# A change to a kernel

A Trainium2 kernel in raw Bass. Each change is traced through the code before it is run; then its result is given, and at the end why.

## The inputs

From the reference program:

~~~python
D_MODEL = 1024
BATCH = 1
SEQ = 512
DEPTH = 2
CHUNK = 64
N_MEM = 256
RMS_EPS = 1e-6
S5_WIDTH = D_MODEL // 2
S5_GROUP = 16
S5_GROUPS = S5_WIDTH // S5_GROUP
S5_STATE = 64
S5_DT_MIN = 0.001
S5_DT_MAX = 0.1
GDN_HEAD_DIM = 128
GDN_WIDTH = D_MODEL // 2
GDN_HEADS = GDN_WIDTH // GDN_HEAD_DIM
GDN_CONV = 4
GDN_DT_MIN = 0.001
GDN_DT_MAX = 0.1
AB_IN = S5_WIDTH + 4 * GDN_WIDTH + 2 * GDN_HEADS
CA_HEADS = 16
CA_HEAD_DIM = D_MODEL // CA_HEADS
CA_LEFT_CHUNKS = 8
CA_BAND = (CA_LEFT_CHUNKS + 1) * CHUNK
MAX_REL_DIST = 128
XA_HEADS = 4
XA_HEAD_DIM = D_MODEL // XA_HEADS
FFN_HIDDEN = -(-8 * D_MODEL // (3 * 256)) * 256
N_EVEN = (DEPTH + 1) // 2
N_ODD = DEPTH // 2
kernel_name = "hybrid_s5_deltanet_chunkattn_encoder"
F32 = jnp.float32
~~~

The reference program's inputs, by name, type and shape:

~~~text
x: float32 [1, 512, 1024]
mem: float32 [1, 256, 1024]
ab_norm_g: float32 [1, 1024]
ab_w_in: float32 [1, 1024, 2568]
ab_w_out: float32 [1, 1024, 1024]
s5_a_re: float32 [1, 32, 64]
s5_a_im: float32 [1, 32, 64]
s5_log_dt: float32 [1, 32]
s5_b_re: float32 [1, 32, 64, 16]
s5_b_im: float32 [1, 32, 64, 16]
s5_c_re: float32 [1, 32, 16, 64]
s5_c_im: float32 [1, 32, 16, 64]
s5_d: float32 [1, 32, 16]
s5_w_glu: float32 [1, 512, 512]
s5_b_glu: float32 [1, 512]
gdn_conv_w: float32 [1, 4, 1536]
gdn_a_log: float32 [1, 4]
gdn_dt_bias: float32 [1, 4]
gdn_out_norm_g: float32 [1, 128]
c_norm_g: float32 [1, 1024]
c_w_qkv: float32 [1, 1024, 3072]
c_w_out: float32 [1, 1024, 1024]
c_q_norm_g: float32 [1, 64]
c_k_norm_g: float32 [1, 64]
c_rel_bias: float32 [1, 16, 257]
mem_norm_g: float32 [1024]
xa_norm_g: float32 [2, 1024]
xa_w_q: float32 [2, 1024, 1024]
xa_w_kv: float32 [2, 1024, 2048]
xa_w_out: float32 [2, 1024, 1024]
xa_q_norm_g: float32 [2, 256]
xa_k_norm_g: float32 [2, 256]
f_norm_g: float32 [2, 1024]
f_w_gate: float32 [2, 1024, 2816]
f_w_up: float32 [2, 1024, 2816]
f_w_down: float32 [2, 2816, 1024]
~~~

## The kernel

This version passes the check below. Parts that the changes do not touch are left out, as marked.

~~~python
from contextlib import ExitStack
import concourse.bass as bass
from concourse import mybir
F32 = mybir.dt.float32
F32R = mybir.dt.float32r
ALU = mybir.AluOpType
ACT = mybir.ActivationFunctionType
AX = mybir.AxisListType.X
P = 128
D = 1024
SEQ = 512
N_MEM = 256
DEPTH = 2
KT = D // P
TT = SEQ // P
MT = N_MEM // P
# ... lines 17 to 26 left out
GH = 4
GD = 128
# ... lines 29 to 33 left out
FH = -(-8 * D // (3 * 256)) * 256
FT = FH // P
REL = 128
BAND_W = SEQ
BAND_E = BAND_W + P - 1
# ... lines 39 to 48 left out
N_PAR = _at
# ... lines 50 to 55 left out
def build_program(nc, A, upto=99, dump=None):
    ctx = ExitStack()
    with ctx:
# ... lines 59 to 66 left out
        memT = tensor_at("memT", N_PAR, F32, KT, N_MEM)
        SB0 = N_PAR + KT * N_MEM
        sb = tensor_at("sb", SB0, F32, TOP - SB0)
        ps = ctx.enter_context(nc.psum_tensor("ps", [P, 8, 512], F32))
        sems = {}
        PER_LAYER = {
            "kv_sq": 8, "kv_rt": 1, "kv_v": 4, "kv_kTa": 4, "kv_k": 4, "kv_kTv": 4, "kv_turned": 8,
            "xq_sq": 16, "xq_rt": 2, "xq_qTa": 4, "xq_q": 8, "xq_qTv": 4, "xq_turned": 8,
            "xa_s": 4, "xa_exp": 16, "xa_max": 4, "xa_p": 4, "xa_tr": 8, "xa_pTa": 4, "xa_pTv": 4,
            "xa_o": 8, "xa_oa": 8, "xa_ov": 8,
# ... lines 77 to 92 stand in the diff
            head, _, tail = name.partition("_")
            for what, tags in SERIES.items():
                if head in tags and in_series(what, tail, head) is not None:
                    return f"{what}_{tail}", sum(in_series(what, tail, t) or 0 for t in tags[:tags.index(head)])
            if head[-1].isdigit() and f"{head[:-1]}_{tail}" in PER_LAYER:
                base_name = f"{head[:-1]}_{tail}"
                return base_name, int(head[-1]) * PER_LAYER[base_name]
            return name, 0
        def sem(name):
            name = named(name)[0]
            if name not in sems:
                sems[name] = ctx.enter_context(nc.semaphore(name))
            return sems[name]
# ... lines 106 to 131 left out
        slots = [fixed(4096), fixed(4096)]
        ss2 = fixed(2, TT)
        nrm = fixed(2, TT)
        rinv = fixed(TT)
        spare = fixed(2)
        warm = fixed(1)
        rms_m = fixed(3, MT)
        top = TOP
        base = -(-fixed.at // 8) * 8
        def pcol(name, i=0):
            return par[:, PAR[name][0] + i:PAR[name][0] + i + 1]
        def pcols(name):
            return par[:, PAR[name][0]:PAR[name][0] + PAR[name][1]]
        def ccol(name):
            return con[:, CON[name]:CON[name] + P]
        ident = ccol("ident")
# ... lines 148 to 150 left out
        def full(slot, nk=KT, n=512):
# ... lines 152 to 159 left out
        AB_PIECES = len(panels)
# ... lines 161 to 181 left out
        PIECE0 = len(panels)
# ... lines 183 to 186 left out
            add_pieces(f"cao{i}", A["c_w_out"], 512 * i)
        add_xa_ffn(1)
        where = {name: n for n, (name, _) in enumerate(panels)}
# ... lines 190 to 202 stand in the diff
        raw_all = tensor_at("raw", slots_at, F32, 2, PIECE)
        raw = [raw_all[:, s, :] for s in range(2)]
        w_hi = rounded("w_hi", slots_at + 2 * PIECE, 2, PIECE)
        w_lo_late = rounded("w_lo", base + 8192, 2, PIECE)
        w_lo_ab = rounded("w_lo_ab", arena + 7680, 2, PIECE)
        def w_lo(n):
# ... lines 209 to 215 stand in the diff
                a.wait_ge(panel_used, n - 1 if n < PIECE0 else max(n - 1, PIECE0))
            a.activation(w_hi[:, n % 2, :], raw[n % 2], ACT.Copy).then_inc(sem("w_hi"), 1)
        def piece_lo(v, n):
            v.wait_ge(sem("w_hi"), nth(n) + 1)
            v.tensor_tensor(w_lo(n)[:, n % 2, :], raw[n % 2], w_hi[:, n % 2, :].bitcast(F32), ALU.subtract).then_inc(sem("w_lo"), 1)
        split = {"a": 0, "v": 0}
        def upto(name, ahead=0):
            return min(where[name] + ahead, len(panels) - 1) + 1
        def pieces_hi(a, name, ahead=0):
            for n in range(split["a"], upto(name, ahead)):
                if not AB_PIECES <= n < PIECE0:
                    piece_hi(a, n)
            split["a"] = upto(name, ahead)
        def pieces_lo(v, name, ahead=0):
            for n in range(split["v"], upto(name, ahead)):
                if not AB_PIECES <= n < PIECE0:
                    piece_lo(v, n)
            split["v"] = upto(name, ahead)
# ... lines 234 to 243 left out
        def bc(ap, axis, n):
            v = ap.unsqueeze(axis)
            shape = list(v.shape)
            shape[axis] = n
            return v.broadcast_to(shape)
        count = {}
        def after(name, n):
            return n + named(name)[1]
        def link(eng, ins, name):
            ins.then_inc(sem(name), 1)
# ... lines 254 to 313 stand in the diff
            count[name] = count.get(name, 0) + 1
            a.wait_ge(sem("act_warm"), count[name])
        def squares_act(a, t, x, junk, dst, ready=None, ahead=None):
            for half in range(2):
                if ahead is not None:
                    pieces_hi(a, ahead, half)
                if half == 1:
                    sqrt_table(a)
                for i in range(x.shape[1]):
                    if ready is not None:
                        a.wait_ge(sem(ready), after(ready, half * x.shape[1] + i + 1))
                    n = half * x.shape[1] + i
                    if n >= 2:
                        a.wait_ge(sem(f"{t}_sq"), after(f"{t}_sq", n - 1))
# ... lines 328 to 335 stand in the diff
            for kh in range(2):
                w = take_split(pe, f"{name}_{kh}", 4)
                for i in range(tiles):
                    if kh == 0 and bank_free is not None:
                        bank_free(i)
                    for k in range(4):
                        kk = 4 * kh + k
                        if i == 0 and ready is not None:
                            ready(kk)
                        ins = product(pe, ps[:, bank + i, :], of(srcT, kk, slice(i * P, (i + 1) * P)), of(w, k), kk == 0, kk == KT - 1)
                    if i == tiles - 1:
                        ins.then_inc(panel_used, 1)
                    elif kh == 1:
                        ins.then_inc(sem(f"{t}_mm"), 1)
        def rows_wait(eng, t, name, tiles, j, i):
            if i < tiles - 1:
                eng.wait_ge(sem(f"{t}_mm"), after(f"{t}_mm", j * (tiles - 1) + i + 1))
            else:
                eng.wait_ge(panel_used, where[f"{name}_1"] + 1)
        def outproj_pe(pe, t, names, srcT, ready):
            for half, name in enumerate(names):
                w = full(take(pe, name))
                for i in range(TT):
# ... lines 359 to 365 left out
                    else:
                        ins.then_inc(panel_used, 1)
# ... lines 368 to 370 left out
        def outproj_dve(v, t, names, x):
            for half in range(2):
                if t != "mo":
                    pieces_lo(v, f"{names[1]}_1", half)
                for i in range(TT):
# ... lines 376 to 379 left out
                    else:
                        v.wait_ge(panel_used, where[names[half]] + 1)
# ... lines 382 to 389 left out
        hT0 = (rounded("h0_hi", hT_at, KT, SEQ), rounded("h0_lo", arena + 7680 + 4096, KT, SEQ))
        x = reg(hT_at, TT, D)
        assert arena == mix.at
        x0 = reg(base, TT, D)
        h0 = x0
# ... lines 395 to 441 left out
                    pe.wait_ge(sem("conv"), n - 7)
# ... lines 443 to 459 left out
            link(v, v.tensor_scalar(y, b, pcol("conv", 3 * 12 + n), None, ALU.mult), "dve_step")
            for s in (1, 2, 3):
                ins = v.scalar_tensor_tensor(y[:, s:SEQ], b[:, 0:SEQ - s], pcol("conv", (3 - s) * 12 + n),
                                             y[:, s:SEQ], ALU.mult, ALU.add)
# ... lines 464 to 466 left out
                    ins.then_inc(sem("conv"), 1)
        def silu_act(a, n):
            a.wait_ge(sem("conv"), n + 1)
# ... lines 470 to 476 left out
                              ps[:, n % 8, :].rearrange("p (c l) -> p c l", l=8), ACT.Copy).then_inc(sem("u_s"), 1)
# ... lines 478 to 502 left out
        def s5_params_pool(g):
# ... lines 504 to 510 left out
            src = sm["th"]
            for c in PI_PARTS:
                link(g, g.tensor_scalar(sm["t"], sm["n"], c, None, ALU.mult), ch)
                link(g, g.tensor_tensor(sm["r"], src, sm["t"], ALU.subtract), ch)
                src = sm["r"]
# ... lines 516 to 542 left out
            g.wait_ge(sem("bc_in"), 16)
# ... lines 544 to 579 left out
            link(v, v.tensor_tensor(V_re, cr, vr, ALU.mult), "dve_step")
            link(v, v.tensor_tensor(t1, ci, vi, ALU.mult), "dve_step")
# ... lines 582 to 588 left out
                v.tensor_copy(pad[:, :, r, r * S5_CH:(r + 1) * S5_CH], c8[:, :, r, :]).then_inc(sem("s5_pad"), 1)
# ... lines 590 to 592 left out
        def s5_g_dve(v, n):
# ... lines 594 to 597 left out
            gs = slice(8 * n, 8 * n + 8)
# ... lines 599 to 603 left out
            link(v, v.tensor_tensor(t, hi, bc(B2[:, gs, :], 2, 8), ALU.mult), "dve_step")
# ... lines 605 to 619 left out
                    pe.wait_ge(sem("s5_pad"), after("s5_pad", 8))
# ... lines 621 to 635 left out
            pe.wait_ge(sem("u_s"), 4)
# ... lines 637 to 651 left out
            sp.wait_ge(sem("u_s"), 4)
# ... lines 653 to 658 left out
                             u_dram[:, :, l * S5_C:(l + 1) * S5_C].rearrange("g c n -> c g n")).then_inc(sem("u_in"), 16)
# ... lines 660 to 662 left out
            pe.wait_ge(sem("u_in"), 16 * 8)
# ... lines 664 to 713 left out
        def s5_y_evac(eng, b):
            dst = yS[0:S5_C].rearrange("p i (g two c) -> p i g two c", two=2, c=S5_CH)[:, :, 4 * (b % 4):4 * (b % 4) + 4, b // 4, :]
# ... lines 716 to 719 left out
                a.activation(*s5_y_evac(a, b), ACT.Copy).then_inc(sem("y_a"), 1)
# ... lines 721 to 723 left out
                v.tensor_copy(*s5_y_evac(v, b)).then_inc(sem("y_v"), 1)
        def s5_back_pe(pe):
            for f in range(4):
                pe.wait_ge(sem(("y_a", "y_v")[f % 2]), after(("y_a", "y_v")[f % 2], 3 + f // 2))
# ... lines 728 to 764 left out
        k_bg, v_b, k_t = gd(TT, GH, GD), gd(TT, GH, GD), gd(TT, GH, GD)
        q_gT = gd(TT, GH, P)
        A_T, QK_T = gd(TT, GH, P), gd(TT, GH, P)
        U_m, T_m, Y_m, A_l = gd(TT, GH, P), gd(TT, GH, P), gd(TT, GH, P), gd(TT, GH, P)
        g_bc = gd(GH, P)
        state = gd(GH, GD)
        w_c = gd(2, GH * GD)
        gs = {n: gd(TT, GH) for n in "z az e1 l1 sp g eb beta gc tail gamma ss_o r_o".split()}
# ... lines 773 to 776 left out
        co = {n: gd(GH) for n in "q qg k kb kbg kt".split()}
# ... lines 778 to 781 left out
        def logits_dve(v):
            v.wait_ge(sem("logit_mm"), 1)
            b = ps[:, 7, 0:TT * 16].rearrange("p (i a n) -> p i a n", i=TT, a=2)
            link(v, v.tensor_copy(logits, b[:, :, 0, :]), "dve_step")
            v.tensor_tensor(logits, logits, b[:, :, 1, :], ALU.add).then_inc(sem("logit"), 1)
# ... lines 787 to 793 left out
            link(v, v.scalar_tensor_tensor(gs["sp"], gs["z"], 0.0, gs["l1"], ALU.max, ALU.add), ch)
            link(v, v.tensor_tensor(gs["sp"], gs["sp"], bc(ea, 1, TT), ALU.mult), ch)
# ... lines 796 to 800 left out
            link(v, v.tensor_tensor(gs["tail"].rearrange("p a b -> p (a b)"), ps[:, 7, 16:32],
                                    gs["gc"].rearrange("p a b -> p (a b)"), ALU.subtract), "gcum")
        def gates_act(a):
            a.wait_ge(sem("gate_in"), 1)
            link(a, a.activation(gs["e1"], gs["az"], ACT.Exp, scale=-1.0), "act_step")
            a.activation(gs["l1"], gs["e1"], ACT.Ln, bias=pcol("one")).then_inc(sem("gate_fn"), 1)
            a.activation(gs["eb"], lg[:, :, GH:2 * GH], ACT.Exp, scale=-1.0).then_inc(sem("gate_fn"), 1)
            a.activation(ea, pcols("a_log"), ACT.Exp).then_inc(sem("gate_fn"), 1)
            a.wait_ge(sem("gcum"), 1)
            a.activation(gs["gamma"], gs["gc"], ACT.Exp).then_inc(sem("decays"), 1)
            a.activation(gs["tail"], gs["tail"], ACT.Exp).then_inc(sem("decays"), 1)
            a.activation(dec.rearrange("p a b -> p (a b)"), ps[:, 7, 32:64], ACT.Exp).then_inc(sem("decays"), 1)
        def gates_pe(pe):
# ... lines 814 to 816 left out
            for n, m in enumerate(("inc", "same", "first", "second")):
                ins = pe.matmul(ps[:, 7, 16 * n:16 * n + 16], ccol(m), g, start=True, stop=True)
            ins.then_inc(sem("gcum_mm"), 1)
        def gdn_turn_pe(pe, i):
            if i == 0:
# ... lines 822 to 834 stand in the diff
                pe.wait_ge(sem("g_at"), 2 * i)
            for n, src in enumerate((q_n, k_n, k_b, q_g)):
                for h in range(GH):
                    ins = pe.transpose(ps[:, 3 + n, h * P:(h + 1) * P], src[:, h, :], ident)
                ins.then_inc(sem("g_back"), 1)
        def gdn_prod_pe(pe, i):
# ... lines 841 to 847 left out
            pe.wait_ge(sem("g_bc"), i + 1)
            for h in range(GH):
                ins = pe.matmul(ps[:, 4, h * P:(h + 1) * P], g_bc[:, h, :], ccol("inc"), start=True, stop=True)
            ins.then_inc(sem("g_row"), 1)
        def gdn_tok_act(a, i):
            for n in range(2):
                a.wait_ge(sem("g_tr"), 3 * i + n + 1)
                if i > 0:
                    a.wait_ge(sem("g_ss"), 2 * i - 1 + n)
# ... lines 857 to 862 stand in the diff
            for n, dst in enumerate((q_nT, k_nT, k_bT, q_gT[:, i, :, :])):
                a.wait_ge(sem("g_back"), 4 * i + n + 1)
                a.activation(dst, ps[:, 3 + n, :].rearrange("p (a b) -> p a b", a=GH), ACT.Copy).then_inc(sem("g_ft"), 1)
# ... lines 866 to 868 left out
        def gdn_tok_dve(v, i):
# ... lines 870 to 877 left out
            link(v, v.tensor_scalar(co["q"], rq[:, 0, :], GD ** -0.5, None, ALU.mult), ch)
            link(v, v.tensor_tensor(co["qg"], co["q"], gs["gamma"][:, i, :], ALU.mult), ch)
            link(v, v.tensor_tensor(co["kb"], rq[:, 1, :], gs["beta"][:, i, :], ALU.mult), ch)
            link(v, v.tensor_tensor(co["kbg"], co["kb"], gs["gamma"][:, i, :], ALU.mult), ch)
            link(v, v.tensor_tensor(co["kt"], rq[:, 1, :], gs["tail"][:, i, :], ALU.mult), ch)
# ... lines 883 to 893 stand in the diff
                v.scalar_tensor_tensor(dec_m[:, h, :], ps[:, 4, h * P:(h + 1) * P], gs["gc"][:, i, h:h + 1],
                                            ccol("neg"), ALU.subtract, ALU.add).then_inc(sem("g_diff"), 1)
# ... lines 896 to 905 stand in the diff
                    if l == 0:
                        g.wait_ge(sem("g_u"), TT)
                    else:
                        g.wait_ge(sem("sv_y"), (l - 1) * TT + i + 1)
                    g.tensor_tensor(A_l[:, i], A_T[:, i], bc(ccol(f"m{l + 2}"), 1, GH), ALU.mult).then_inc(sem("sv_mask"), 1)
        def solve_pe(pe):
            for i in range(TT):
                pe.wait_ge(sem("g_u"), TT)
                if i >= 2:
                    pe.wait_ge(sem("sv_t0"), i - 1)
                for h in range(GH):
                    ins = pe.transpose(ps[:, i % 2, h * P:(h + 1) * P], U_m[:, i, h, :], ident)
# ... lines 918 to 927 left out
                        pe.wait_ge(sem("sv_yc"), n - 1)
# ... lines 929 to 933 left out
                    pe.wait_ge(sem("sv_yc"), n + 1)
# ... lines 935 to 946 left out
        def solve_act(a):
            for i in range(TT):
                a.wait_ge(sem("sv_tr"), i + 1)
                a.activation(flat3(T_m[:, i]), ps[:, i % 2, :], ACT.Copy).then_inc(sem("sv_t0"), 1)
            for n in range(LEVELS * TT):
# ... lines 952 to 954 left out
                a.activation(flat3(Y_m[:, n % TT]), ps[:, n % 2, :], ACT.Copy).then_inc(sem("sv_yc"), 1)
        def solve_dve(v):
            for n in range(LEVELS * TT):
# ... lines 958 to 961 left out
                v.tensor_tensor(flat3(U_m[:, i]), flat3(U_m[:, i]), ps[:, 2 + n % 3, :], ALU.subtract).then_inc(sem("sv_u"), 1)
                if n < (LEVELS - 1) * TT:
# ... lines 964 to 969 stand in the diff
                ins.then_inc(sem("uw"), 1)
                for h in range(GH):
                    ins = pe.matmul(ps[:, 2 * i + 1, h * P:(h + 1) * P], k_bg[:, i, h, :], U_m[:, i, h, :], start=True, stop=True)
                ins.then_inc(sem("uw"), 1)
        def uw_act(a):
            for i in range(TT):
                a.wait_ge(sem("uw"), 2 * i + 1)
                a.activation(flat3(u_n[:, i]), ps[:, 2 * i, :], ACT.Copy).then_inc(sem("u_c"), 1)
        def uw_dve(v):
            v.memset(state, 0.0).then_inc(sem("s_new"), 1)
            for i in range(TT):
                v.wait_ge(sem("uw"), 2 * i + 2)
# ... lines 982 to 1005 left out
        def rec_dve(v):
            for c in range(NCH):
# ... lines 1008 to 1013 left out
                v.tensor_tensor(w_c[r, c % 2, :], flat3(u_n[r, i]), ps[r, c % 2, :], ALU.subtract).then_inc(sem("r_w"), 1)
# ... lines 1015 to 1024 left out
        def gout_act(a):
# ... lines 1026 to 1029 left out
            a.activation(gs["r_o"], gs["ss_o"], ACT.Sqrt, bias=pcol("eps"), scale=1.0 / GD).then_inc(sem("go_rt"), 1)
        def gout_dve(v):
            for i in range(TT):
                v.wait_ge(sem("go_sq"), i + 1)
                v.tensor_reduce(gs["ss_o"][:, i, :], A_l[:, i], AX, ALU.add).then_inc(sem("go_ss"), 1)
            v.wait_ge(sem("go_rt"), 1)
            link(v, v.reciprocal(gs["r_o"], gs["r_o"]), "dve_step")
            for i in range(TT):
                v.tensor_tensor(o_t[:, i], o_t[:, i], bc(gs["r_o"][:, i, :], 2, GD), ALU.mult).then_inc(sem("go_n"), 1)
            for h in range(GH):
                v.wait_ge(sem("go_tr"), h + 1)
                v.scalar_tensor_tensor(catT[:, 4 + h, :], ps[:, 4 + h, :], pcol("gdn_g"), gateT[:, h, :], ALU.mult, ALU.mult).then_inc(sem("gdn_done"), 1)
# ... lines 1042 to 1048 left out
        def xres_sp(sp):
            sp.wait_ge(sem("g_at"), 2 * TT)
            sp.wait_ge(sem("g_row"), TT)
# ... lines 1052 to 1054 left out
        hT = (rounded("h_hi", low.at, KT, SEQ), rounded("h_lo", low.at + 4096, KT, SEQ))
        oT = hT
        high_a = high(4096)
# ... lines 1058 to 1061 left out
        high_f = high(4096)
        at_b, at_c, at_d, at_e, at_f = (arena + 4096 * n for n in range(1, 6))
        rows = lambda v, n=TT: v[:, 0:n * D].rearrange("p (i n) -> p i n", i=n)
        feat = lambda v: v.rearrange("p (k n) -> p k n", k=KT)
        h_rows = rows(high_a)
        q_rows = h_rows
        qT = feat(high_b)
        mem_T = (rounded("mem_hi", at_b, KT, N_MEM), rounded("mem_lo", at_b + 2048, KT, N_MEM))
        xk_rows = rows(reg(at_c, 2048), MT)
        sq_junk = reg(at_c + 2048, 1024)
        xk_T = reg(at_d, KT, N_MEM)
# ... lines 1073 to 1097 stand in the diff
            t = f"kv{l}"
            for j in range(2):
                pieces_hi(a, f"kv{l}{j}_1", 2)
                for i in range(MT):
# ... lines 1102 to 1110 left out
            a.activation(kr, kss, ACT.Sqrt, bias=pcol("eps"), scale=1.0 / XD).then_inc(sem(f"{t}_rt"), 1)
            pieces_hi(a, f"kv{l}3_1")
            for i in range(MT):
                kv_wait(a, l, 2, i)
                a.activation(xv[:, i, 0:512], ps[:, 4 + i, :], ACT.Copy).then_inc(sem(f"{t}_v"), 1)
            pieces_hi(a, f"kv{l}3_1", 1)
            for i in range(MT):
                kv_wait(a, l, 3, i)
                a.activation(xv[:, i, 512:1024], ps[:, 6 + i, :], ACT.Copy).then_inc(sem(f"{t}_v"), 1)
            for k in range(0, KT, 2):
                a.wait_ge(sem(f"{t}_turned"), after(f"{t}_turned", k + 1))
                a.activation(xk_T[:, k, :], ps[:, k, 0:N_MEM], ACT.Copy, scale=pcol(f"xk_g{l}", 0)).then_inc(sem(f"{t}_kTa"), 1)
        def kv_dve(v, l):
# ... lines 1124 to 1127 left out
            for j in range(2):
                for i in range(MT):
                    v.tensor_tensor(xk_rows[:, i, j * 512:(j + 1) * 512].rearrange("p (h n) -> p h n", h=2),
                                         ps[:, 2 * j + i, :].rearrange("p (h n) -> p h n", h=2),
                                         bc(kr[:, i, 2 * j:2 * j + 2], 2, XD), ALU.mult).then_inc(sem(f"{t}_k"), 1)
            pieces_lo(v, f"kv{l}3_1", 1)
            for k in range(1, KT, 2):
                v.wait_ge(sem(f"{t}_turned"), after(f"{t}_turned", k + 1))
                v.tensor_scalar(xk_T[:, k, :], ps[:, k, 0:N_MEM], pcol(f"xk_g{l}", 1), None, ALU.mult).then_inc(sem(f"{t}_kTv"), 1)
        def kv_turn_pe(pe, l):
# ... lines 1138 to 1140 left out
            for k in range(KT):
                for i in range(MT):
                    ins = pe.transpose(ps[:, k, i * P:(i + 1) * P], xk_rows[:, i, k * P:(k + 1) * P], ident)
                ins.then_inc(sem(f"{t}_turned"), 1)
        def xq_pe(pe, l):
            t = f"xq{l}"
            for j in range(2):
                rows_pe(pe, t, f"xq{l}{j}", hT, TT, 4 * j,
                        ready=(lambda k: ready_T(pe, f"x{l}", k)) if j == 0 else None,
                        bank_free=lambda i: ready_T(pe, f"x{l}", 4 * j + i))
            for k in range(KT):
# ... lines 1152 to 1154 left out
                ins.then_inc(sem(f"{t}_turned"), 1)
        def xq_act(a, l):
            t = f"xq{l}"
            for j in range(2):
# ... lines 1159 to 1165 left out
                            a.wait_ge(sem(f"{t}_sq"), after(f"{t}_sq", n - 3))
                        a.activation(sq_junk[:, (n % 4) * 256:(n % 4 + 1) * 256], ps[:, 4 * j + i, h * 256:(h + 1) * 256], ACT.Square,
                                          accum_out=qss[:, i, 2 * j + h:2 * j + h + 1]).then_inc(sem(f"{t}_sq"), 1)
# ... lines 1169 to 1174 stand in the diff
        def xq_dve(v, l):
            t = f"xq{l}"
            for j in range(2):
                pieces_lo(v, f"xq{l}1_1", j)
                v.wait_ge(sem(f"{t}_rt"), after(f"{t}_rt", j + 1))
                r = qr[:, :, 2 * j:2 * j + 2]
                link(v, v.reciprocal(r, r), "dve_step")
                link(v, v.tensor_scalar(r, r, XD ** -0.5, None, ALU.mult), "dve_step")
                for i in range(TT):
# ... lines 1184 to 1189 stand in the diff
        def xa_scores_pe(pe, l, h):
            t = f"xa{l}"
            if h == 0:
                for k in range(KT):
                    pe.wait_ge(sem(f"xq{l}_qT{'av'[k % 2]}"), after(f"xq{l}_qT{'av'[k % 2]}", k // 2 + 1))
                    pe.wait_ge(sem(f"kv{l}_kT{'av'[k % 2]}"), after(f"kv{l}_kT{'av'[k % 2]}", k // 2 + 1))
# ... lines 1196 to 1284 left out
        def ffn_up_pe(pe, l):
            n0 = where[f"gu{l}_0"]
# ... lines 1287 to 1298 left out
        def ffn_up_act(a, l):
            n0 = where[f"gu{l}_0"]
            with a.Fori(0, FT // 2) as j:
                for s in range(2):
                    slot = (n0 + s) % 2
# ... lines 1304 to 1310 left out
        def ffn_up_dve(v, l):
            n0 = where[f"gu{l}_0"]
            v.memset(spare[:, 0:1], 0.0).then_inc(sem(f"f{l}_free"), 2)
            with v.Fori(0, FT // 2) as j:
                for s in range(2):
                    slot = (n0 + s) % 2
# ... lines 1317 to 1368 left out
        def ca_proj_pe(pe):
# ... lines 1370 to 1374 left out
            for p in range(6):
                rows_pe(pe, "ca", f"ca{p}", hT, TT, 4 * (p % 2),
                        ready=(lambda k: ready_T(pe, "c", k)) if p == 0 else None,
# ... lines 1378 to 1394 left out
        def ca_proj_dve(v):
            link(v, v.tensor_scalar(cq_scaled, pcol("cq_g"), CD ** -0.5, None, ALU.mult), "c_scale")
            for n in range(16):
# ... lines 1398 to 1403 left out
                dst = (q_rows if n < 8 else ck_rows)[:, n % 4, (n // 4 % 2) * 512:(n // 4 % 2 + 1) * 512]
# ... lines 1405 to 1413 left out
                    pe.wait_ge(sem(f"c_T{'av'[m % 2]}"), after(f"c_T{'av'[m % 2]}", (m - 8) // 2 + 1))
# ... lines 1415 to 1417 left out
        def ca_turn_evac(eng, act):
            for m in range(0 if act else 1, 16, 2):
                eng.wait_ge(sem("ca_turned"), m + 1)
                dst, src = (cqT if m < 8 else ckT)[:, m % 8, :], ps[:, m % 8, :]
                if m < 8:
                    dst, src = dst.rearrange("p (i n) -> p i n", i=TT), src.rearrange("p (i n) -> p i n", i=TT)[:, :, ::-1]
                scale = cq_scaled if m < 8 else pcol("ck_g")
# ... lines 1425 to 1460 left out
        def ca_copy(eng, h, s):
# ... lines 1462 to 1464 left out
            dst, src = pT_c[h % 2][:, s, s * P:SEQ], ps[:, 4 + (4 * h + s) % 3, s * P:SEQ]
# ... lines 1466 to 1477 left out
        def ca_sp(sp, h):
# ... lines 1479 to 1483 left out
            src = bass.AP(e.tensor, h * BAND_E, [[1, P], [1, BAND_W]])
            sp.dma_start(bias_ring[:, h % 4, :], src).then_inc(sem(f"bias_in{h % 4}"), 16)
        def ca_act(a):
# ... lines 1487 to 1493 left out
            for h in range(CH):
# ... lines 1495 to 1500 left out
                a.activation(c_oT[0][r, h // 2, :].rearrange("p (i n) -> p i n", i=TT),
                                  ps[r, 7, :].rearrange("p (i n) -> p i n", i=TT)[:, :, ::-1], ACT.Copy).then_inc(sem("c_oc"), 1)
        def ca_dve(v):
            def sums(h):
# ... lines 1505 to 1508 left out
                for i in range(TT):
                    n = (i + 1) * P
                    v.wait_ge(sem("c_s"), 4 * h + i + 1)
                    v.tensor_tensor_reduce(out=p_c[h % 2][:, i, 0:n], in0=ps[:, i, 0:n],
                                                in1=bias_ring[:, h % 4, BAND_W - n:BAND_W], scale=1.0, scalar=-3.0e38,
                                                op0=ALU.add, op1=ALU.max, accum_out=c_max[:, h % 2, i:i + 1]).then_inc(sem("c_s2"), 1)
                v.wait_ge(sem("c_s2"), 4 * h + 4)
                v.tensor_scalar(c_neg[:, h % 2, :], c_max[:, h % 2, :], -1.0, None, ALU.mult).then_inc(sem("c_max"), 1)
            def out_lo(h):
                r = slice(64 * (h % 2), 64 * (h % 2) + 64)
                v.wait_ge(sem("c_oc"), h + 1)
                v.tensor_tensor(c_oT[1][r, h // 2, :].rearrange("p (i n) -> p i n", i=TT),
                                ps[r, 7, :].rearrange("p (i n) -> p i n", i=TT)[:, :, ::-1],
                                c_oT[0][r, h // 2, :].bitcast(F32).rearrange("p (i n) -> p i n", i=TT), ALU.subtract).then_inc(sem("c_ol"), 1)
# ... lines 1523 to 1540 left out
            out_lo(CH - 1)
        def load_panel(sp, name):
            n = where[name]
# ... lines 1544 to 1557 stand in the diff
        block = ctx.enter_context(nc.Block())
        abo, cao = ["abo0", "abo1"], ["cao0", "cao1"]
        xo = [[f"xo{l}0", f"xo{l}1"] for l in range(DEPTH)]
        @block.sync
        def _(sp):
            sp.dma_start(par, A["par"]).then_inc(sem("par_in"), 16)
            sp.dma_start(x0, A["x"].rearrange("(i p) n -> p i n", p=P)).then_inc(sem("x_in"), 16)
            sp.dma_start(con, A["con"]).then_inc(sem("con_in"), 16)
            load_pieces(sp, "ab0_0", "ab0_1")
            sp.dma_start(w_ab, A["ab_w_in"][:, 2560:2568].rearrange("(k p) n -> p k n", p=P)).then_inc(sem("wab_in"), 16)
            sp.dma_start(s5_bc, A["s5_bc"]).then_inc(sem("bc_in"), 16)
# ... lines 1569 to 1587 left out
        def _(pe):
# ... lines 1589 to 1613 left out
            def cat_ready(k):
                if k == 0:
                    pe.wait_ge(sem("gdn_done"), GH)
            outproj_pe(pe, "mo", abo, catT, cat_ready)
# ... lines 1618 to 1627 stand in the diff
                pe.wait_ge(sem(f"kv{l}_kTa"), after(f"kv{l}_kTa", 4))
                pe.wait_ge(sem(f"kv{l}_kTv"), after(f"kv{l}_kTv", 4))
                norm_pe(pe, f"x{l}", x, h_rows)
# ... lines 1631 to 1634 left out
                pe.wait_ge(sem(f"xo{l}_x"), after(f"xo{l}_x", 8))
# ... lines 1636 to 1640 left out
                if l == 0:
# ... lines 1642 to 1647 left out
                    split_outproj_pe(pe, "co", cao, c_oT)
                    pe.wait_ge(sem("co_x"), after("co_x", 8))
        @block.scalar
        def _(a):
# ... lines 1652 to 1658 stand in the diff
            for n in range(12):
                pieces_hi(a, *ab_ahead(n))
                silu_act(a, n)
            for n in range(12, 16):
                pieces_hi(a, *ab_ahead(n))
# ... lines 1664 to 1679 left out
            solve_act(a)
            uw_act(a)
            rec_act(a)
# ... lines 1683 to 1708 stand in the diff
                    ca_act(a)
                    mem_split_act(a)
        @block.vector
        def _(v):
# ... lines 1713 to 1716 left out
            v.tensor_tensor(w_ab_split[:, :, 1, :], w_ab, w_ab_split[:, :, 0, :].bitcast(F32), ALU.subtract).then_inc(sem("wab_lo"), 1)
# ... lines 1718 to 1737 left out
                gdn_prod_dve(v, i)
            solve_dve(v)
# ... lines 1740 to 1749 stand in the diff
                xq_dve(v, l)
                xa_dve(v, l)
                outproj_dve(v, f"xo{l}", xo[l], x)
                norm_dve(v, f"f{l}", x, h_rows, ss2, hT, f"f_g{l}", (f"xo{l}1_1", 2))
                ffn_up_dve(v, l)
                down_dve(v, l)
                if l == 0:
                    norm_dve(v, "c", x, h_rows, ss2, hT, "c_g", (f"dn0_{FT // 2 - 1}", 2))
                    ca_proj_dve(v)
                    pieces_lo(v, "ca5_1", 1)
# ... lines 1760 to 1773 stand in the diff
    import numpy as np
    f = {k: np.ascontiguousarray(np.asarray(v)) for k, v in inputs.items()}
# ... lines 1776 to 1780 left out
    both = lambda a: np.concatenate([ri(a), gp(a)], 1)
    ones = np.ones((P, 1), np.float32)
    sgn = np.concatenate([-ones[:64], ones[64:]], 0)
    parts = {
# ... lines 1785 to 1832 left out
~~~

## The check

Each version is built for the chip and then run in the instruction-level simulator with its race detector on. The run must end, and the outputs must be finite and agree with the reference within bounds. A version can fail by a data race, a semaphore race, a deadlock, NaN or inf, wrong values, a read of memory that it has not written, or a refusal by the build. The simulator fills memory that was never written with NaN and refuses most reads of bytes that still belong to an earlier tile. The race detector takes semaphore waits and drains, with what follows from them, as order. Queue order serves between TensorE's matmuls and transposes, except in the row-tile case below; on another engine it does not order a compute instruction's write after an earlier compute instruction's read, whatever the distance. It also counts as data races, when nothing orders them, two engines on one PSUM bank and 32-partition quadrant, reads included; two matmuls from different row tiles of one tiling mode into one bank and quadrant; and two Pool instructions in which different Q7 cores both read or both write the same 16 partitions, the cores being counted from each operand's start partition. A wait on an engine's compute instruction covers its earlier compute instructions. Most reads of SBUF or PSUM bytes last written under another tensor's name are refused, padding included.

## Change 1, to the kernel above

~~~diff
--- before.py
+++ after.py
@@ -77,16 +77,16 @@
             "f_mm": FT, "f_silu": FT, "f_free": FT + 2, "f_ahi": FT, "f_alo": FT + 2,
         }
         SERIES = {"norm": ("n0", "m", "x0", "f0", "c", "x1", "f1"), "back": ("mo", "kv0", "xq0", "xo0", "d0", "ca", "co", "kv1", "xq1", "xo1", "d1")}
-        GOES_ON = {"s5_pad": ("conv", 12), "y_v": ("conv", 20), "y_a": ("u_s", 4)}
-        PLAIN = ("m",)
+        GOES_ON = {"glu_landed": ("wab_in", 16), "abo0_landed": ("bc_in", 16), "abo1_landed": ("u_in", 128), "g_v": ("u_s", 8),
+                   "s5_pad": ("conv", 12), "y_v": ("conv", 20), "y_a": ("u_s", 4)}
         def in_series(what, tail, tag):
             if what == "back":
                 if tail == "mm":
                     return {"kv": 4 * (MT - 1), "ca": 6 * (TT - 1), "d": 2 * TT - 1}.get(tag.rstrip("01"), 2 * (TT - 1))
                 return 2 * TT if tail == "x" and tag.rstrip("01") in ("mo", "xo", "d", "co") else None
             n = MT if tag == "m" else TT
-            return {"sq": 2 * n, "sum": 1, "root": 1, "rinv": 1, "hv": n // 2 if tag in PLAIN else n, "ha": n // 2 if tag in PLAIN else 0,
-                    "turned": KT, "outa": KT // 2 if tag in PLAIN else KT, "outv": KT // 2 if tag in PLAIN else KT}.get(tail)
+            return {"sq": 2 * n, "sum": 1, "root": 1, "rinv": 1, "hv": n,
+                    "turned": KT, "outa": KT, "outv": KT}.get(tail)
         def named(name):
             if name in GOES_ON:
                 return GOES_ON[name]
@@ -190,13 +190,13 @@
         landed = []
         tally = [0, 0]
         for n, (_, parts) in enumerate(panels):
-            tally[n % 2] += 16 * len(parts)
+            if not AB_PIECES <= n < PIECE0:
+                tally[n % 2] += 16 * len(parts)
             landed.append(tally[n % 2])
         slot_landed = [sem("slot0_landed"), sem("slot1_landed")]
         panel_used = sem("panel_used")
         def take(pe, name):
-            n = where[name]
-            pe.wait_ge(slot_landed[n % 2], landed[n])
+            pe.wait_ge(sem(f"{name}_landed"), after(f"{name}_landed", 16))
             return slots[whole_slot[name]]
         PIECE = 2048
         arena = base + (KT + 3 * GH + GH + KT) * SEQ
@@ -209,7 +209,7 @@
             return w_lo_late if n >= PIECE0 else w_lo_ab
         def nth(n):
             return n if n < AB_PIECES else n - (PIECE0 - AB_PIECES)
-        whole_slot = {"glu": 0, "abo0": 1, "abo1": 0}
+        whole_slot = {"glu": 1, "abo0": 0, "abo1": 1}
         def piece_hi(a, n):
             a.wait_ge(slot_landed[n % 2], landed[n])
             if n >= 2:
@@ -254,60 +254,42 @@
             name = named(name)[0]
             count[name] = count.get(name, 0) + 1
             eng.wait_ge(sem(name), count[name])
-        def norm_dve(v, t, x, h, r_in, dst, gain, ahead=None):
+        def norm_rows_dve(v, t, x, h, r_in):
             n = x.shape[1]
             v.wait_ge(sem(f"{t}_sq"), after(f"{t}_sq", 2 * n))
             link(v, v.tensor_tensor(nrm[:, 0, 0:n], r_in[:, 0, 0:n], r_in[:, 1, 0:n], ALU.add), f"{t}_sum")
             v.wait_ge(sem(f"{t}_root"), after(f"{t}_root", 1))
             link(v, v.reciprocal(rinv[:, 0:n], nrm[:, 1, 0:n]), f"{t}_rinv")
-            for i in range(0, n, 2 if t in PLAIN else 1):
+            for i in range(n):
                 v.tensor_scalar(h[:, i, :], x[:, i, :], rinv[:, i:i + 1], None, ALU.mult).then_inc(sem(f"{t}_hv"), 1)
-            if ahead is not None:
-                pieces_lo(v, *ahead)
-            if t not in PLAIN:
-                for k in range(KT):
-                    v.wait_ge(sem(f"{t}_outa"), after(f"{t}_outa", k + 1))
-                    v.scalar_tensor_tensor(dst[1][:, k, :], ps[:, k, :], pcol(gain, k), dst[0][:, k, :].bitcast(F32),
-                                           ALU.mult, ALU.subtract).then_inc(sem(f"{t}_outv"), 1)
-                return
-            for k in range(1, KT, 2):
-                v.wait_ge(sem(f"{t}_turned"), after(f"{t}_turned", k + 1))
-                v.tensor_scalar(dst[:, k, :], ps[:, k, 0:n * P], pcol(gain, k), None, ALU.mult).then_inc(sem(f"{t}_outv"), 1)
-        def norm_act(a, t, x, h, r_in, dst, gain, ahead=None):
-            n = x.shape[1]
+        def norm_out_dve(v, t, n, dst, gain, ahead):
+            pieces_lo(v, *ahead)
+            for k in range(KT):
+                v.wait_ge(sem(f"{t}_outa"), after(f"{t}_outa", k + 1))
+                v.scalar_tensor_tensor(dst[1][:, k, :], ps[:, k, 0:n * P], pcol(gain, k), dst[0][:, k, :].bitcast(F32),
+                                       ALU.mult, ALU.subtract).then_inc(sem(f"{t}_outv"), 1)
+        def norm_dve(v, t, x, h, r_in, dst, gain, ahead):
+            norm_rows_dve(v, t, x, h, r_in)
+            norm_out_dve(v, t, x.shape[1], dst, gain, ahead)
+        def norm_root_act(a, t, n):
             a.wait_ge(sem(f"{t}_sum"), after(f"{t}_sum", 1))
             a.activation(nrm[:, 1, 0:n], nrm[:, 0, 0:n], ACT.Sqrt, bias=pcol("eps"), scale=1.0 / D).then_inc(sem(f"{t}_root"), 1)
-            if t in PLAIN:
-                a.wait_ge(sem(f"{t}_rinv"), after(f"{t}_rinv", 1))
-            if t in PLAIN:
-                for i in range(1, n, 2):
-                    a.activation(h[:, i, :], x[:, i, :], ACT.Copy, scale=rinv[:, i:i + 1]).then_inc(sem(f"{t}_ha"), 1)
-            if ahead is not None:
-                pieces_hi(a, *ahead)
-            if t not in PLAIN:
-                for k in range(KT):
-                    a.wait_ge(sem(f"{t}_turned"), after(f"{t}_turned", k + 1))
-                    a.activation(dst[0][:, k, :], ps[:, k, :], ACT.Copy, scale=pcol(gain, k)).then_inc(sem(f"{t}_outa"), 1)
-                return
-            for k in range(0, KT, 2):
+        def norm_out_act(a, t, n, dst, gain, ahead):
+            pieces_hi(a, *ahead)
+            for k in range(KT):
                 a.wait_ge(sem(f"{t}_turned"), after(f"{t}_turned", k + 1))
-                a.activation(dst[:, k, :], ps[:, k, 0:n * P], ACT.Copy, scale=pcol(gain, k)).then_inc(sem(f"{t}_outa"), 1)
+                a.activation(dst[0][:, k, :], ps[:, k, 0:n * P], ACT.Copy, scale=pcol(gain, k)).then_inc(sem(f"{t}_outa"), 1)
+        def norm_act(a, t, n, dst, gain, ahead):
+            norm_root_act(a, t, n)
+            norm_out_act(a, t, n, dst, gain, ahead)
         def norm_pe(pe, t, x, h):
             n = x.shape[1]
-            if t not in PLAIN:
-                for k in range(KT):
-                    for i in range(n):
-                        if k == 0:
-                            pe.wait_ge(sem(f"{t}_hv"), after(f"{t}_hv", i + 1))
-                        ins = pe.transpose(ps[:, k, i * P:(i + 1) * P], h[:, i, k * P:(k + 1) * P], ident)
-                    ins.then_inc(sem(f"{t}_turned"), 1)
-                return
-            for i in range(n):
-                pe.wait_ge(sem(f"{t}_h{'va'[i % 2]}"), after(f"{t}_h{'va'[i % 2]}", i // 2 + 1))
-                for k in range(KT):
+            for k in range(KT):
+                for i in range(n):
+                    if k == 0:
+                        pe.wait_ge(sem(f"{t}_hv"), after(f"{t}_hv", i + 1))
                     ins = pe.transpose(ps[:, k, i * P:(i + 1) * P], h[:, i, k * P:(k + 1) * P], ident)
-                    if i == n - 1:
-                        ins.then_inc(sem(f"{t}_turned"), 1)
+                ins.then_inc(sem(f"{t}_turned"), 1)
         def sqrt_table(a):
             a.activation(warm, pcol("one"), ACT.Sqrt).then_inc(sem("act_warm"), 1)
             name = "act_warm"
@@ -328,8 +310,6 @@
                     a.activation(junk[:, (n % 2) * 512:(n % 2 + 1) * 512], x[:, i, half * 512:(half + 1) * 512], ACT.Square,
                                       accum_out=dst[:, half, i:i + 1]).then_inc(sem(f"{t}_sq"), 1)
             a.wait_ge(sem(f"{t}_sq"), after(f"{t}_sq", 2 * x.shape[1]))
-        def plain_ready(pe, t, k):
-            pe.wait_ge(sem(f"{t}_out{'av'[k % 2]}"), after(f"{t}_out{'av'[k % 2]}", k // 2 + 1))
         def ready_T(pe, t, k):
             pe.wait_ge(sem(f"{t}_outv"), after(f"{t}_outv", k + 1))
         def rows_pe(pe, t, name, srcT, tiles, bank, ready=None, bank_free=None):
@@ -822,13 +802,14 @@
                 pe.wait_ge(sem("qkv_s"), 12)
                 pe.wait_ge(sem("y_d"), 4)
             else:
-                pe.wait_ge(sem("g_tok"), 7 * i)
+                pe.wait_ge(sem("g_tok"), 6 * i)
+                pe.wait_ge(sem("g_v"), after("g_v", 4 * i))
             for n in range(3):
                 for h in range(GH):
                     ins = pe.transpose(ps[:, n, h * P:(h + 1) * P], qkvT[:, n * GH + h, i * P:(i + 1) * P], ident)
                 ins.then_inc(sem("g_tr"), 1)
         def gdn_back_pe(pe, i):
-            pe.wait_ge(sem("g_tok"), 7 * i + 4)
+            pe.wait_ge(sem("g_tok"), 6 * i + 4)
             if i == 0:
                 pe.wait_ge(sem("glu_s"), 4)
             else:
@@ -857,6 +838,12 @@
                 a.activation(A_l[:, n, :, :].rearrange("p a b -> p (a b)"), ps[:, n, :], ACT.Square).then_inc(sem("g_sq"), 1)
             a.wait_ge(sem("g_ss"), 2 * i + 2)
             a.activation(rq, ssq, ACT.Sqrt, bias=pcol("eps")).then_inc(sem("g_rt"), 1)
+            a.wait_ge(sem("g_tr"), 3 * i + 3)
+            for h in range(GH):
+                a.activation(v_b[:, i, h, :], ps[:, 2, h * P:(h + 1) * P], ACT.Copy, scale=gs["beta"][:, i, h:h + 1]).then_inc(sem("g_v"), 1)
+            if i > 0:
+                a.wait_ge(sem("g_row"), i)
+            a.activation(g_bc, bc(gs["g"][:, i, :], 2, P), ACT.Copy).then_inc(sem("g_bc"), 1)
         def gdn_back_act(a, i):
             if i > 0:
                 a.wait_ge(sem("g_row"), i)
@@ -883,11 +870,10 @@
             if i > 0:
                 v.wait_ge(sem("g_back"), 4 * i)
                 v.wait_ge(sem("g_row"), i)
-            v.wait_ge(sem("g_tr"), 3 * i + 3)
+            v.wait_ge(sem("g_tr"), 3 * i + 2)
             for dst, bank, c in ((q_n, 0, co["q"]), (k_n, 1, rq[:, 1, :]), (k_b, 1, co["kb"]), (q_g, 0, co["qg"]),
-                                 (k_bg[:, i], 1, co["kbg"]), (v_b[:, i], 2, gs["beta"][:, i, :]), (k_t[:, i], 1, co["kt"])):
+                                 (k_bg[:, i], 1, co["kbg"]), (k_t[:, i], 1, co["kt"])):
                 v.tensor_tensor(dst, ps[:, bank, :].rearrange("p (a b) -> p a b", a=GH), bc(c, 2, GD), ALU.mult).then_inc(sem("g_tok"), 1)
-            v.tensor_copy(g_bc, bc(gs["g"][:, i, :], 2, P)).then_inc(sem("g_bc"), 1)
         def gdn_prod_dve(v, i):
             v.wait_ge(sem("g_row"), i + 1)
             for h in range(GH):
@@ -896,10 +882,12 @@
             v.wait_ge(sem("g_dec"), i + 1)
             for dst, bank in ((A_T, 7), (QK_T, 3)):
                 v.tensor_tensor(dst[:, i], ps[:, bank, :].rearrange("p (a b) -> p a b", a=GH), dec_m, ALU.mult).then_inc(sem("g_at"), 1)
-            v.wait_ge(sem("g_at"), 2 * i + 2)
-            link(v, v.tensor_tensor(U_m[:, i], A_T[:, i], bc(ccol("m1"), 1, GH), ALU.mult), "dve_step")
-            v.tensor_tensor(U_m[:, i], bc(ident, 1, GH), U_m[:, i], ALU.subtract).then_inc(sem("g_u"), 1)
         LEVELS = 5
+        def solve_start_pool(g):
+            for i in range(TT):
+                g.wait_ge(sem("g_at"), 2 * i + 1)
+                link(g, g.tensor_tensor(U_m[:, i], A_T[:, i], bc(ccol("m1"), 1, GH), ALU.mult), "s5_pool")
+                g.tensor_tensor(U_m[:, i], bc(ident, 1, GH), U_m[:, i], ALU.subtract).then_inc(sem("g_u"), 1)
         def solve_masks_pool(g):
             for l in range(LEVELS):
                 for i in range(TT):
@@ -964,6 +952,7 @@
                     v.tensor_tensor(flat3(T_m[:, i]), flat3(T_m[:, i]), ps[:, 5 + n % 3, :], ALU.subtract).then_inc(sem("sv_t"), 1)
         def uw_pe(pe):
             pe.wait_ge(sem("sv_u"), LEVELS * TT)
+            pe.wait_ge(sem("g_v"), after("g_v", 4 * TT))
             for i in range(TT):
                 for h in range(GH):
                     ins = pe.matmul(ps[:, 2 * i, h * P:(h + 1) * P], U_m[:, i, h, :], v_b[:, i, h, :], start=True, stop=True)
@@ -1073,25 +1062,29 @@
         xv = reg(at_d + 2048, MT, D)
         p_x = [reg(at_e + 1024 * n, TT, N_MEM) for n in range(2)]
         pT_x = [reg(at_e + 2048 + 1024 * n, MT, SEQ) for n in range(2)]
-        mem_x = rows(high_f, MT)
+        mem_x = rows(high_a, MT)
         xs = Space(at_f + 2048 + 1200, at_f + 4096)
         kss, kr = xs(MT, XH), xs(MT, XH)
         qss, qr = xs(TT, XH), xs(TT, XH)
         nmax = xs(2, TT)
         psum_x = xs(2, TT)
         prec = xs(2, TT)
+        def mem_keep_pool(g):
+            g.wait_ge(sem("m_outv"), after("m_outv", KT))
+            g.tensor_tensor(memT, mem_T[0].bitcast(F32), mem_T[1].bitcast(F32), ALU.add).then_inc(sem("mem_kept"), 1)
         def mem_split_act(a):
+            a.wait_ge(sem("mem_kept"), 1)
             a.activation(mem_T[0], memT, ACT.Copy).then_inc(sem("mem_hi"), 1)
-        def mem_split_dve(v, l):
-            v.wait_ge(sem("mem_hi"), l + 1)
+        def mem_split_dve(v):
+            v.wait_ge(sem("mem_hi"), 1)
             v.tensor_tensor(mem_T[1], memT, mem_T[0].bitcast(F32), ALU.subtract).then_inc(sem("mem_lo"), 1)
         def mem_sp(sp):
-            sp.wait_ge(sem("gdn_done"), GH)
+            sp.wait_ge(sem("uw"), 2 * TT)
             sp.dma_start(mem_x, A["mem"].rearrange("(i p) n -> p i n", p=P)).then_inc(sem("mem_in"), 16)
         def kv_pe(pe, l):
             t = f"kv{l}"
             for j in range(4):
-                rows_pe(pe, t, f"kv{l}{j}", mem_T, MT, 2 * j)
+                rows_pe(pe, t, f"kv{l}{j}", mem_T, MT, 2 * j, ready=(lambda k: ready_T(pe, "m", k)) if l == 0 and j == 0 else None)
         def kv_wait(eng, l, j, i):
             rows_wait(eng, f"kv{l}", f"kv{l}{j}", MT, j, i)
         def kv_act(a, l):
@@ -1169,6 +1162,7 @@
                 a.wait_ge(sem(f"{t}_sq"), after(f"{t}_sq", 8 * (j + 1)))
                 a.activation(qr[:, :, 2 * j:2 * j + 2], qss[:, :, 2 * j:2 * j + 2], ACT.Sqrt, bias=pcol("eps"),
                              scale=1.0 / XD).then_inc(sem(f"{t}_rt"), 1)
+            a.wait_ge(sem("mem_kept"), 1)
             for k in range(0, KT, 2):
                 a.wait_ge(sem(f"{t}_turned"), after(f"{t}_turned", k + 1))
                 a.activation(qT[:, k, :], ps[:, k, :], ACT.Copy, scale=pcol(f"xq_g{l}", 0)).then_inc(sem(f"{t}_qTa"), 1)
@@ -1184,6 +1178,7 @@
                     v.tensor_tensor(q_rows[:, i, j * 512:(j + 1) * 512].rearrange("p (h n) -> p h n", h=2),
                                          ps[:, 4 * j + i, :].rearrange("p (h n) -> p h n", h=2),
                                          bc(qr[:, i, 2 * j:2 * j + 2], 2, XD), ALU.mult).then_inc(sem(f"{t}_q"), 1)
+            v.wait_ge(sem("mem_kept"), 1)
             for k in range(1, KT, 2):
                 v.wait_ge(sem(f"{t}_turned"), after(f"{t}_turned", k + 1))
                 v.tensor_scalar(qT[:, k, :], ps[:, k, :], pcol(f"xq_g{l}", 1), None, ALU.mult).then_inc(sem(f"{t}_qTv"), 1)
@@ -1544,14 +1539,18 @@
             if n >= PIECE0 + 2 or 2 <= n < AB_PIECES:
                 sp.wait_ge(sem("w_lo"), nth(n - 2) + 1)
             elif n >= PIECE0:
-                sp.wait_ge(panel_used, PIECE0)
-            elif n == AB_PIECES:
+                sp.wait_ge(panel_used, where["abo0"] + 1)
+            elif name == "glu":
+                sp.wait_ge(panel_used, AB_PIECES)
+            elif name == "abo0":
                 sp.wait_ge(sem("w_lo"), AB_PIECES)
-            elif n > AB_PIECES:
-                sp.wait_ge(panel_used, n - 1)
-            slot = slots[whole_slot[name]] if name in whole_slot else raw[n % 2]
+            elif name == "abo1":
+                sp.wait_ge(panel_used, where["glu"] + 1)
             for dst, src in panels[n][1]:
-                sp.dma_start(dst(slot), src).then_inc(slot_landed[n % 2], 16)
+                if name in whole_slot:
+                    sp.dma_start(dst(slots[whole_slot[name]]), src).then_inc(sem(f"{name}_landed"), 16)
+                else:
+                    sp.dma_start(dst(raw[n % 2]), src).then_inc(slot_landed[n % 2], 16)
         def load_pieces(sp, first, last):
             for n in range(where[first], where[last] + 1):
                 load_panel(sp, panels[n][0])
@@ -1618,10 +1617,8 @@
             pe.wait_ge(sem("mo_x"), after("mo_x", 8))
             norm_pe(pe, "m", mem_x, mem_x)
             for l in range(DEPTH):
-                if l == 0:
+                if l == 1:
                     pe.wait_ge(sem("mem_lo"), 1)
-                else:
-                    pe.wait_ge(sem("mem_lo"), 2)
                 kv_pe(pe, l)
                 kv_turn_pe(pe, l)
                 pe.wait_ge(sem(f"kv{l}_v"), after(f"kv{l}_v", 4))
@@ -1652,7 +1649,7 @@
             a.wait_ge(sem("x_in"), 16)
             squares_act(a, "n0", x0, sq_junk0, ss2)
             a.wait_ge(sem("par_in"), 16)
-            norm_act(a, "n0", x0, h0, ss2, hT0, "ab_g", ("ab0_1",))
+            norm_act(a, "n0", TT, hT0, "ab_g", ("ab0_1",))
             a.wait_ge(sem("wab_in"), 16)
             a.activation(w_ab_split[:, :, 0, :], w_ab, ACT.Copy).then_inc(sem("wab_hi"), 1)
             s5_params_act(a)
@@ -1683,26 +1680,23 @@
             gout_act(a)
             a.wait_ge(sem("mem_in"), 16)
             squares_act(a, "m", mem_x, sq_junk, rms_m)
-            norm_act(a, "m", mem_x, mem_x, rms_m, memT, "mem_g", ("kv00_1",))
-            a.wait_ge(sem("m_outa"), after("m_outa", KT // 2))
-            a.wait_ge(sem("m_outv"), after("m_outv", KT // 2))
-            mem_split_act(a)
+            norm_act(a, "m", MT, mem_T, "mem_g", ("kv00_1",))
             squares_act(a, "x0", x, sq_junk, ss2, "mo_x")
             for l in range(DEPTH):
                 if l == 1:
                     squares_act(a, "x1", x, sq_junk, ss2, "co_x", "cao1_1")
                 pieces_hi(a, f"kv{l}0_1")
                 kv_act(a, l)
-                norm_act(a, f"x{l}", x, h_rows, ss2, hT, f"xa_g{l}", (f"kv{l}3_1", 2))
+                norm_act(a, f"x{l}", TT, hT, f"xa_g{l}", (f"kv{l}3_1", 2))
                 xq_act(a, l)
                 xa_act(a, l)
                 squares_act(a, f"f{l}", x, sq_junk, ss2, f"xo{l}_x", f"xo{l}1_1")
-                norm_act(a, f"f{l}", x, h_rows, ss2, hT, f"f_g{l}", (f"xo{l}1_1", 2))
+                norm_act(a, f"f{l}", TT, hT, f"f_g{l}", (f"xo{l}1_1", 2))
                 ffn_up_act(a, l)
                 pieces_hi(a, f"dn{l}_{FT // 2 - 1}", 1)
                 if l == 0:
                     squares_act(a, "c", x, gs_junk, ss2, "d0_x")
-                    norm_act(a, "c", x, h_rows, ss2, hT, "c_g", (f"dn0_{FT // 2 - 1}", 2))
+                    norm_act(a, "c", TT, hT, "c_g", (f"dn0_{FT // 2 - 1}", 2))
                     ca_proj_act(a)
                     ca_turn_evac(a, True)
                     pieces_hi(a, "ca5_1", 2)
@@ -1740,10 +1734,10 @@
             uw_dve(v)
             rec_dve(v)
             gout_dve(v)
+            norm_rows_dve(v, "m", mem_x, mem_x, rms_m)
             v.wait_ge(sem("x_in"), 32)
             outproj_dve(v, "mo", abo, x)
-            norm_dve(v, "m", mem_x, mem_x, rms_m, memT, "mem_g", ("kv00_1",))
-            mem_split_dve(v, 0)
+            norm_out_dve(v, "m", MT, mem_T, "mem_g", ("kv00_1",))
             for l in range(DEPTH):
                 kv_dve(v, l)
                 norm_dve(v, f"x{l}", x, h_rows, ss2, hT, f"xa_g{l}", (f"kv{l}3_1", 2))
@@ -1760,14 +1754,16 @@
                     ca_turn_evac(v, False)
                     pieces_lo(v, "ca5_1", 2)
                     ca_dve(v)
-                    mem_split_dve(v, 1)
+                    mem_split_dve(v)
                     outproj_dve(v, "co", cao, x)
         @block.gpsimd
         def _(g):
             g.wait_ge(sem("par_in"), 16)
             s5_params_pool(g)
             g.wait_ge(sem("con_in"), 16)
+            solve_start_pool(g)
             solve_masks_pool(g)
+            mem_keep_pool(g)
             ffn_up_pool(g, 0)
             ffn_up_pool(g, 1)
 def _layout(inputs):
~~~

### Trace

1. The diff, in order.
- Names: `GOES_ON` puts `glu_landed` on `wab_in` (+16), `abo0_landed` on `bc_in` (+16), `abo1_landed` on `u_in` (+128) and `g_v` on `u_s` (+8). `PLAIN` goes, and with it `ha`.
- Loads: whole panels leave the `tally`. `take` waits 16 on its own name. `whole_slot` swaps the slots, and `load_panel` changes its waits.
- Norms: split into rows, root and out parts. The norm of `m` now writes the `mem_T` pair.
- GDN: `v_b` (bank 2) and `g_bc` move to ScalarE. `g_tok` counts 6 per tile. `U_m` moves to Pool in `solve_start_pool`. `uw_pe` waits on `g_v`.
- Memory: `mem_x` moves to `high_a`, loaded after `uw` 8. Pool fills `memT`. `mem_kept` guards `qT` and the later split.
- Streams: VectorE does the rows of `m` before `mo`. Pool gains two calls.

2. Slots. `raw` starts at `slots_at` and spans 2*2048 words; `w_hi` starts 4096 words later. The two slots of 4096 therefore appear to be `raw` (slot 0) and `w_hi` (slot 1). `abo0` in slot 0 waits `w_lo` AB_PIECES, after which nobody reads `raw`. `glu` in slot 1 waits `panel_used` AB_PIECES, so PE has read every `w_hi`. `abo1` waits for `glu` used. The next raw pieces wait for `abo0` used, and their `piece_hi` waits `panel_used >= PIECE0`, hence `abo1` used. The slots agree.

3. Does a shared landing semaphore let an old wait be met early? ScalarE passes `wab_in` 16 before its remaining `w_hi` pieces, and `glu` is issued only after PE used them all, so 32 is clean. `abo1` follows use of `glu`. If the S5 path precedes it, `u_in` 128 has been consumed; that PE order is partly left out. `abo0` on `bc_in` needs Pool past its 16 wait, and the link lies in omitted SP and S5 lines. The part count of `glu` is also left out. None of this yields a finding.

4. Tile work, i=0, 2, 3. Bank 2 is transposed at count `g_tr` 3i+3 and ScalarE waits for exactly that. It scales four heads, giving `g_v` 4, 12, 16 (raw 12, 20, 24). The next turn waits `g_tok` 6i and `g_v` 4i before rewriting banks 0 to 2. The `u_s` increments below 8 are ScalarE's own earlier ones. `beta` comes from VectorE, and its later `g_ss` was waited for. `g_bc` is rewritten only after `g_row` i. `g_tok` 6i+4 still covers q_n, k_n, k_b and q_g, the first four of the tuple.

5. `solve_start_pool`, operands: `A_T`, `U_m`, `con` are all SBUF, so Pool may use them. Both inputs start at partition 0, so cores keep their own partitions. The first product is linked with `s5_pool` before the subtract reads `U_m`. `con_in` was waited for. The data side holds: tile 3 waits `g_at` 7, and `A_T` is the first of the pair.

6. What else did the old `g_u` carry? The removed lines were VectorE's `v.wait_ge(sem("g_at"), 2 * i + 2)` followed by two VectorE instructions ending in `g_u`. So `g_u` 4 implied `g_at` 8: both products of tile 3 complete, `(A_T, 7), (QK_T, 3)`. Now `g_u` 4 implies only `g_at` 7. The read of bank 3 for `QK_T[:, 3]` is not covered.

7. Does PE touch bank 3 before some other wait covers that read? `solve_pe` waits `g_u` TT, then transposes into banks `i % 2`, waiting `sv_t0` (ScalarE). The U product of step n goes to bank `2 + n % 3`, as `solve_dve` reads it: n=0 bank 2, n=1 bank 3, n=2 bank 4. The printed wait before it is `sv_yc` n+1, which ScalarE raises in `solve_act` from its copy of bank n%2. The Y product needs Pool's mask and the transposed matrix, and Pool's masks at l=0 wait only `g_u` TT. None of these traces to VectorE beyond `g_at` 7.

8. Could a `sv_u` wait order it? A ring of three banks needs the first such wait at n=3, the reuse of bank 2. At n=1 each U_m tile is still in its first level. Lines 918-927, 929-933 and 935-946 are partly left out, but the version before needed no `g_at` 8 there because `g_u` brought it. `gdn_back_pe` waits only `g_at` 2i, at most 6. `xres_sp` waits for 8, but on SP. So VectorE's read of bank 3 and PE's write of bank 3, same quadrants, have no printed order. The Trainium skill's PSUM page treats two engines on one bank and quadrant as a collision and asks for semaphore guarding by bank. The long gap in time is no order for the detector.

9. Other solve banks: 0 and 1 were last read before `g_at` 7. ScalarE's bank 2 read for `v_b` precedes its `sv_yc` increments. Bank 4's reads were before `g_at` 7, and bank 7's is `g_at` 7 itself. Only bank 3 is loose.

10. `mem_x`: if `high_a` begins at `arena`, it holds the k_bg/v_b bytes, whose last readers are the `uw` products; 8 increments cover them. The layout of `high` and `gd` is left out. The later `h_rows` writes follow VectorE's `m_outa` waits, hence all turns.

11. `mem_T`: PE's first kv product waits `m_outv` kk+1 for kk 0 to 7 during tile 0, covering bank 0 at once, bank 1 after 4, and the others after 8. Pool reads the pair after `m_outv` 8. `qT` writers wait `mem_kept`. The second split is counted 1 and 1 and agrees. The rows of `m` on VectorE need only ScalarE's root, issued before `pieces_hi` waits for PE, so no cycle appears.

12. Weighing. The loss of `g_at` 8 behind `g_u` leaves bank 3 unordered on every schedule, early in the solve. The unseen-line doubts on `bc_in` and the `glu` parts are weaker. The forecast is a data race on PSUM bank 3 between VectorE's last `QK_T` read and PE's solve product n=1, unless an omitted PE wait covers it.

Verdict before the run: it fails with a data race (chance of passing: 17 in 100).

### Result

The version failed with a data race.

~~~text
PsumBankConflict: PSUM bank conflict (core 0): PE WRITE(ps) and the earlier DVE READ(ps) both use PSUM bank 3, partitions 0-31, and nothing orders them: the earlier instruction is DVE instruction #220 and engine PE is only synchronized with DVE instructions through #219.
Prior Instruction I-8813 : DVE TensorTensor out=[dt.float32@sb_set+37920:[[50792, 128], [1, 512]]] in=[dt.float32@ps_set+1536:[[4096, 128], [1, 512]], dt.float32@sb_set+25632:[[50792, 128], [1, 512]]] op=AluOpType.mult  update:S[g_at]++1
Current Instruction I-1640 :  PE Matmult wait:S[sv_yc]>=2 out=[dt.float32@ps_set+1536:[[4096, 128], [1, 128]]] in=[dt.float32@sb_set+38944:[[50792, 128], [1, 128]], dt.float32@sb_set+43040:[[50792, 128], [1, 128]]] start_tensor_calc=True stop_tensor_calc=True tile_size=(128, 128) tile_position=(0, 0) 
~~~

## Trying a fix

Step 6 found this fault. DVE #220 is tile 3's `QK_T` product, the eighth `g_at`. PE waits `sv_yc` 2 at n=1 and writes bank 3, covered only through #219, the seventh. PE needs `g_at` 8; waiting in `solve_pe` leaves Pool's earlier start intact.

~~~diff
--- before.py
+++ after.py
@@ -898,4 +898,5 @@
                     g.tensor_tensor(A_l[:, i], A_T[:, i], bc(ccol(f"m{l + 2}"), 1, GH), ALU.mult).then_inc(sem("sv_mask"), 1)
         def solve_pe(pe):
+            pe.wait_ge(sem("g_at"), 2 * TT)
             for i in range(TT):
                 pe.wait_ge(sem("g_u"), TT)
~~~

The wait for `g_at` 8 stands before every solve transpose and product, so the read of bank 3 is ordered before PE's write. VectorE reaches 8 from `g_row` and `g_dec`, which need nothing of the solve, so no cycle appears. Pool still starts each tile after `A_T`. The remaining risk is a hidden fault in the part-omitted layout of `mem_x` at `high_a`, in the shared landing counts or in the `mem_T` handover. Chance of passing: 77 in 100.

The patched version passed the check.

The pass confirms that `g_at` 8 in `solve_pe` orders the last `QK_T` read before the solve products and that no further fault shows; the patched version was not run on a chip. The patch cures the fault and keeps Pool's start at 2i+1. It holds the first transposes, into banks 0 and 1, back until 8 too; a wait before the first bank 3 product, or `2 * i + 2` in `solve_start_pool`, would also supply the order.

## Why change 1 failed

Two engines in one PSUM bank and quadrant need a semaphore order, reads included; the rule comes from the message and the Trainium skill's PSUM page. Before the change VectorE itself raised `g_u` after both products of a tile, so PE's one wait on `g_u` covered them.

On a chip, #220 follows #219 directly, while PE must first sit through Pool products, transposes and copies. An overlap is thus improbable yet not excluded by any wait; not run.

The trace in hindsight. The forecast was right, and by the true cause. Steps 6 and 7 decided it, and both hold. Step 7 rested partly on left-out lines of `solve_pe`; the message settles that no omitted wait covers the read. The doubts of step 3 on `bc_in` and the `glu` part count, and the layout assumed in step 10, rested on unseen lines. The patched version leaves them unchanged and passes, so they are no fault under this check. No second fault was named.

To carry over. When a semaphore's increment moves to another engine, list what the old increment implied for each waiter, including PSUM bank reads that the moved work itself does not need, and check that the new engine's own waits or another wait still cover it.
